# A change to a kernel

A Trainium2 kernel in raw Bass. Each change is traced through the code before it is run; then its result is given, and at the end why.

## The inputs

From the reference program:

~~~python
D_MODEL = 1024
BATCH = 1
SEQ = 512
DEPTH = 2
DEC_BATCH = 1
DEC_SEQ = 64
PAST_LEN = 256
CHUNK = 64
N_MEM = 256
HEAD_DIM = 64
SB_HEADS = 8
SB_WIDTH = SB_HEADS * HEAD_DIM
CONV_WIDTH = 256
CONV_K = 3
HG_HEADS = 4
HG_WIDTH = HG_HEADS * HEAD_DIM
MIX_WIDTH = SB_WIDTH + CONV_WIDTH + HG_WIDTH
MEM_HEADS = 4
MEM_HEAD_DIM = D_MODEL // MEM_HEADS
D_FF = 2816
Q_BLOCK = 128
N_SUBLAYERS = 4
EPS = 1e-6
F_FLOOR = 1e-30
IN_SPLITS = (SB_WIDTH,) * 3 + (CONV_WIDTH,) * 3 + (HG_WIDTH,) * 4
IN_WIDTH = sum(IN_SPLITS)
IN_OFFSETS = tuple(int(o) for o in np.cumsum(IN_SPLITS)[:-1])
kernel_name = "hybrid_stream_sb_conv_hgrn2_step"
_drawn_inputs = setup_inputs
def setup_inputs(seed: int = 0) -> dict:
    key = jax.random.key(seed)
    ks = jax.random.split(key, 32)
    f32 = jnp.float32
    def nrm(k, shape, scale=1.0):
        return jax.random.normal(k, shape, f32) * scale
    def wt(k, shape, fan_in):
        return jax.random.normal(k, shape, f32) * fan_in ** -0.5
    def gain(k, shape):
        return 1.0 + 0.01 * jax.random.normal(k, shape, f32)
    return {
        "x_prompt": nrm(ks[0], (BATCH, SEQ, D_MODEL)),
        "x_sample": nrm(ks[1], (DEC_BATCH, DEC_SEQ, D_MODEL)),
        "mem_prompt": nrm(ks[2], (BATCH, N_MEM, D_MODEL)),
        "cache_sb_k": nrm(ks[3], (DEPTH, DEC_BATCH, PAST_LEN, SB_HEADS, HEAD_DIM)),
        "cache_sb_v": nrm(ks[4], (DEPTH, DEC_BATCH, PAST_LEN, SB_HEADS, HEAD_DIM)),
        "cache_mem_k": nrm(ks[5], (DEPTH, DEC_BATCH, N_MEM, MEM_HEADS, MEM_HEAD_DIM)),
        "cache_mem_v": nrm(ks[6], (DEPTH, DEC_BATCH, N_MEM, MEM_HEADS, MEM_HEAD_DIM)),
        "state_conv": nrm(ks[7], (DEPTH, DEC_BATCH, CONV_K - 1, CONV_WIDTH)),
        "state_hgrn": nrm(ks[8], (DEPTH, DEC_BATCH, HG_HEADS, HEAD_DIM, HEAD_DIM), 0.5),
        "norm_pre": gain(ks[9], (DEPTH, N_SUBLAYERS, D_MODEL)),
        "norm_post": gain(ks[10], (DEPTH, N_SUBLAYERS, D_MODEL)),
        "ffn1_gu": wt(ks[11], (DEPTH, D_MODEL, 2 * D_FF), D_MODEL),
        "ffn1_down": wt(ks[12], (DEPTH, D_FF, D_MODEL), D_FF),
        "w_in": wt(ks[13], (DEPTH, D_MODEL, IN_WIDTH), D_MODEL),
        "conv_w": wt(ks[14], (DEPTH, CONV_K, CONV_WIDTH), CONV_K),
        "hg_lb": nrm(ks[15], (DEPTH, HG_WIDTH), 0.1),
        "hg_norm": gain(ks[16], (DEPTH, HG_WIDTH)),
        "w_out": wt(ks[17], (DEPTH, MIX_WIDTH, D_MODEL), MIX_WIDTH),
        "mem_norm": gain(ks[18], (DEPTH, D_MODEL)),
        "w_mk": wt(ks[19], (DEPTH, D_MODEL, D_MODEL), D_MODEL),
        "w_mv": wt(ks[20], (DEPTH, D_MODEL, D_MODEL), D_MODEL),
        "w_mq": wt(ks[21], (DEPTH, D_MODEL, D_MODEL), D_MODEL),
        "w_mo": wt(ks[22], (DEPTH, D_MODEL, D_MODEL), D_MODEL),
        "ffn2_gu": wt(ks[23], (DEPTH, D_MODEL, 2 * D_FF), D_MODEL),
        "ffn2_down": wt(ks[24], (DEPTH, D_FF, D_MODEL), D_FF),
    }
def setup_inputs(seed=0):
    import zlib
    import numpy as np
    out = dict(_drawn_inputs(seed))
    spreads = {}
    factors = {'norm_post': 3.597, 'hg_norm': 8.0, 'mem_norm': 4.87, 'cache_sb_k': 3.784}
    for name, (base, spread) in spreads.items():
        noise = np.random.default_rng([zlib.crc32(name.encode()), seed]).standard_normal(out[name].shape)
        drawn = base * np.exp(spread * noise) if base else spread * noise
        out[name] = __import__('jax').numpy.asarray(drawn.astype(out[name].dtype))
    for name, factor in factors.items():
        out[name] = (out[name] * factor).astype(out[name].dtype)
    return out
~~~

## The kernel

This version passes the check below. Parts that the changes do not touch are left out, as marked.

~~~python
from contextlib import ExitStack
import concourse.bass as bass
from concourse import mybir
F32 = mybir.dt.float32
F32R = mybir.dt.float32r
BF16 = mybir.dt.bfloat16
U8 = mybir.dt.uint8
ALU = mybir.AluOpType
ACT = mybir.ActivationFunctionType
AX = mybir.AxisListType
P = 128
D = 1024
DEPTH = 2
KD = D // P
SEQ, DEC, PAST, NMEM = 512, 64, 256, 256
T = SEQ + DEC
HT = T // 2
FF = 2816
KF = FF // P
KU = KF // 2
SBH, HD = 8, 64
NCH = SEQ // P
EPS = 1e-6
F_FLOOR = 1e-30
NEG = -1e30
LN_SPLIT = 2.0 ** -60
MH, MHD = 4, 256
Q0, B0, HQ0, K0, C0, HF0, H0, HG0, V0, HI0 = 0, 4, 6, 8, 12, 14, 16, 18, 20, 24
IN_PLACE = ([Q0 + i for i in range(4)] + [K0 + i for i in range(4)] + [V0 + i for i in range(4)]
            + [B0, B0 + 1, C0, C0 + 1, H0, H0 + 1, HQ0, HQ0 + 1, HF0, HF0 + 1, HI0, HI0 + 1, HG0, HG0 + 1])
NIN = len(IN_PLACE)
PHASES = [("F1", 2 * KF, KD), ("D1", 2 * KD, KU), ("IN", NIN, KD), ("OUT", KD, KD), ("MK", KD, KD),
          ("MV", KD, KD), ("MQ", KD, KD), ("MO", KD, KD), ("F2", 2 * KF, KD), ("D2", 2 * KD, KU)]
UNITS = sum(n for _, n, _ in PHASES)
TILES = {"F1": 2 * KF, "D1": KD, "IN": NIN, "OUT": KD, "MK": 0, "MV": 0, "MQ": KD, "MO": KD, "F2": 2 * KF, "D2": KD}
NT = sum(TILES.values())
LEVELS = 8
def unit_base(l, phase):
    names = [p[0] for p in PHASES]
    return l * UNITS + sum(n for _, n, _ in PHASES[:names.index(phase)])
def tile_base(l, phase):
    names = [p[0] for p in PHASES]
    return l * NT + sum(TILES[n] for n in names[:names.index(phase)])
def unit_words(u):
    u %= UNITS
    for _, n, k in PHASES:
        if u < n:
            return k * P
        u -= n
def hybrid_trunk(nc, i, o):
    ctx = ExitStack()
    with ctx:
        def place(name, shape, dt, words):
            return nc.alloc_sbuf_tensor_at(name, shape, dt, offset=16512 + 4 * words)
        x = place("x", [P, KD, T], F32, 0)
        H = KD * T
# ... lines 57 to 59 left out
        G = H + 2 * KD * T
# ... lines 61 to 105 left out
        W = G + 2 * KF * T
# ... lines 107 to 109 left out
        M = W + 6 * KU * P
        sq = place("sq", [P, 2, T], F32, M)
        gt = place("gt", [P, T], F32, M + 2 * T)
        sg = place("sg", [P, T], F32, M + 3 * T)
        ut = place("ut", [P, T], F32, M + 4 * T)
        acc = place("acc", [P, T], F32, M + 5 * T)
        rinv = place("rinv", [P, T], F32, M + 6 * T)
        m0 = M + 7 * T
        cst = place("cst", [P, 5, P], F32, m0)
        lmask = place("lmask", [P, LEVELS, P], U8, m0 + 640)
        par = place("par", [P, 164], F32, m0 + 896)
        small = place("small", [P, 64], F32, m0 + 1064)
        identb = place("identb", [P, P], BF16, m0 + 1136)
        negb = place("negb", [P, P], BF16, m0 + 1200)
        ident, ntri, nones, ones, bones = (cst[:, n, :] for n in range(5))
        eps = small[:, 0:1]
        lbv = small[:, 1:5]
        oml = small[:, 5:9]
        lt = small[:, 9:21]
        mss = small[:, 21:23]
        ebl = small[:, 24:34]
        mx = small[:, 34:42]
        rsum = small[:, 42:50]
        rrec = small[:, 50:58]
        PL = [ctx.enter_context(nc.psum_tensor(f"PL{s}", [P, 2, 512], F32)) for s in range(2)]
        PX = [ctx.enter_context(nc.psum_tensor(f"PX{s}", [P, 2, 512], F32)) for s in range(2)]
        BK = [PX[0][:, 0, :], PX[0][:, 1, :], PX[1][:, 0, :], PX[1][:, 1, :],
              PL[0][:, 0, :], PL[0][:, 1, :], PL[1][:, 0, :], PL[1][:, 1, :]]
        PAIR = [PX[0], PX[1], PL[0], PL[1]]
        def sem(name):
            return ctx.enter_context(nc.semaphore(name))
        cst_l = sem("cst_loaded")
        xin_l = sem("x_loaded")
        w_l = [sem(f"w_loaded{s}") for s in range(2)]
        whi_r, wlo_r = sem("w_hi_ready"), sem("w_lo_ready")
        unit_d = sem("unit_products_done")
        tile_e = sem("psum_tile_emptied")
        mkv_e = sem("memory_tile_emptied")
        sq_r, acc_r, ms_r, rs_r = (sem(n) for n in ("square_ready", "squares_added", "mean_square_ready",
                                                            "root_ready"))
        x_r, hi_r, lo_r, y_r = sem("x_ready"), sem("h_hi_ready"), sem("h_lo_ready"), sem("y_scaled")
        xt_d = sem("x_transposed")
        par_d, par_r = sem("gains_transposed"), sem("gains_ready")
        sg_r, ut_r, pr_r, ahi_r, alo_r = (sem(n) for n in ("silu_ready", "up_ready", "inner_ready",
                                                                 "a_hi_ready", "a_lo_ready"))
        dch, ach, pch = sem("vector_step"), sem("scalar_step"), sem("pool_step")
        cache_l, conv_l = sem("caches_loaded"), sem("conv_state_loaded")
        tp_d, tp_e = sem("token_major_done"), sem("token_major_emptied")
        kout_s = sem("k_rows_stored")
# ... lines 159 to 186 left out
        halves = lambda ap: ap.rearrange("p (h t) -> p h t", h=2)
        POST = {"D1": 0, "OUT": 1, "MO": 2, "D2": 3}
        NU = DEPTH * UNITS
        NXA = NCH + 1
        rows = lambda b: P if b < NCH else DEC
        NJ = 2 + SBH
        tiles_of = lambda job: 3 if job < 2 else NCH
        Z_BASE = [sum(tiles_of(n) for n in range(job)) for job in range(NJ + 1)]
        NZT = Z_BASE[NJ]
        M_END = [sum(1 if n < 2 else NCH for n in range(job + 1)) for job in range(NJ)]
        NMASK = M_END[-1]
        SW = SBH // 2 * DEC
        W_OFF = [0, 512, 896, 1152]
# ... lines 200 to 202 left out
            def view(w):
                return w.rearrange("(k p) m -> p k m", p=P)
            def stream(a, n, kt, src):
                def load(r, s):
                    sp.dma_start(raw[:, s, 0:kt * P].rearrange("p (k m) -> p k m", k=kt), src(r, s)).then_inc(w_l[s], 16)
                first = 0
                if a == 0:
                    load(0, 0)
                    load(0, 1)
                    first = 1
                with sp.Fori(first, n // 2) as r:
                    for s in range(2):
                        sp.wait_ge(wlo_r, r * 2 + (a + s - 1))
                        load(r, s)
# ... lines 217 to 229 left out
        def _(pe):
            mm = nc.tensor.matmul
            def products(s, kt, out, lhs, rhs, first, last):
                n = 0
                for k in range(kt):
                    for a, b in ((0, 0), (0, 1), (1, 0)):
                        m = mm(out, lhs(a, k), rhs(b, k), start=(first and n == 0), stop=(last and n == 3 * kt - 1))
                        n += 1
                return m
            wt = lambda s: (lambda part, k: (w_hi, w_lo)[part][:, s, k * P:(k + 1) * P])
            def unit(u, s, hi, lo, kt=KD, k0=0, first=True, last=True, slot=None, gate=None):
                pe.wait_ge(wlo_r, u + 1)
                slot = s if slot is None else slot
                n = 0
                for k in range(kt):
                    if gate:
                        gate(k)
                    for a, b in ((0, 0), (0, 1), (1, 0)):
                        for h in range(2):
                            m = mm(PL[slot][:, h, 0:HT], wt(s)(a, k), (hi, lo)[b][:, k0 + k, h * HT:(h + 1) * HT],
                                   start=(first and n == 0), stop=(last and n == 3 * kt - 1))
                        n += 1
                m.then_inc(unit_d, 1)
            def mean_square(n):
                pe.wait_ge(acc_r, (KD - 1) * (n + 1))
                if n:
                    pe.wait_ge(rs_r, n)
                for h in range(2):
                    m = mm(PX[0][:, h, 0:HT], ones, acc[:, h * HT:(h + 1) * HT], start=True, stop=True)
                m.then_inc(ms_r, 1)
            def h_gate(pn):
                def gate(k):
                    pe.wait_ge(hi_r, KD * pn + k + 1)
                    pe.wait_ge(lo_r, KD * pn + k + 1)
                return gate
            def ffn(l, pu, pd, pn, f):
                a, t = unit_base(l, pu), tile_base(l, pu)
                for s in range(2):
                    if t + s >= 2:
                        pe.wait_ge(tile_e, t + s - 1)
                    unit(a + s, s, h_hi, h_lo, gate=h_gate(pn) if s == 0 else None)
                    if s == 0:
                        mean_square(2 * pn)
                with pe.Fori(1, KF) as r:
                    for s in range(2):
                        pe.wait_ge(tile_e, r * 2 + (t + s - 1))
                        unit(r * 2 + (a + s), s, h_hi, h_lo)
                b, t = unit_base(l, pd), tile_base(l, pd)
                for m in range(KD):
                    pe.wait_ge(tile_e, t + m - 1)
                    for s in range(2):
                        if m == 0:
                            pe.wait_ge(alo_r, KF * f + (KU if s == 0 else KF))
                            pe.wait_ge(ahi_r, KF * f + (KU if s == 0 else KF))
                        unit(b + 2 * m + s, s, a_hi, a_lo, kt=KU, k0=s * KU, first=(s == 0), last=(s == 1), slot=m % 2)
                mean_square(2 * pn + 1)
            pe.wait_ge(cst_l, 16 * 8)
            nc.tensor.transpose(BK[0][:, 0:P], gst1[:, :], ident)
            nc.tensor.transpose(BK[1][:, 0:36], gst2[0:36, :], cst[0:36, 0, 0:36]).then_inc(par_d, 1)
            pe.wait_ge(xin_l, 32)
            for k in range(KD):
                if k >= 2:
                    pe.wait_ge(x_r, k - 1)
                for b in range(NXA):
                    m = nc.tensor.transpose(PL[k % 2][:, b // NCH, (b % NCH) * P:(b % NCH) * P + rows(b)],
                                            xtok[0:rows(b), b, k * P:(k + 1) * P], cst[0:rows(b), 0, 0:rows(b)])
                m.then_inc(xt_d, 1)
            for l in range(DEPTH):
                if l == 0:
                    pe.wait_ge(x_r, KD)
                ffn(l, "F1", "D1", 4 * l, 2 * l)
                pn = 4 * l + 1
                a, t = unit_base(l, "IN"), tile_base(l, "IN")
                for s in range(2):
                    pe.wait_ge(tile_e, t + s - 1)
                    unit(a + s, s, h_hi, h_lo, gate=h_gate(pn) if s == 0 else None)
                    if s == 0:
                        mean_square(2 * pn)
                with pe.Fori(1, NIN // 2) as r:
                    for s in range(2):
                        pe.wait_ge(tile_e, r * 2 + (t + s - 1))
                        unit(r * 2 + (a + s), s, h_hi, h_lo)
                pe.wait_ge(tile_e, t + NIN)
                pe.wait_ge(cache_l, 32 * (l + 1))
                n = 0
                for kind in range(3):
                    for b in range(NXA):
                        if n >= 4:
# ... lines 318 to 463 left out
                a, t = unit_base(l, "OUT"), tile_base(l, "OUT")
                pn = 4 * l + 1
                pe.wait_ge(avhi_r, NJ * (l + 1))
                pe.wait_ge(avlo_r, NJ * (l + 1))
                pe.wait_ge(mixlo_r, 4 * (l + 1))
                for m in range(KD):
                    pe.wait_ge(tile_e, t + m - 1)
                    unit(a + m, m % 2, mix_hi, mix_lo)
                mean_square(2 * pn + 1)
                pe.wait_ge(mn_r, l + 1)
                for n in range(4):
                    if n >= 2:
                        pe.wait_ge(mlo_r, 4 * l + n - 1)
                    for q in range(2):
                        for b in range(2):
                            m = nc.tensor.transpose(BK[2 + n % 2][:, (2 * q + b) * P:(2 * q + b + 1) * P],
                                                    mtok[:, b, (2 * n + q) * P:(2 * n + q + 1) * P], ident)
                    m.then_inc(mt_d, 1)
                pe.wait_ge(mhi_r, 4 * (l + 1))
# ... lines 483 to 494 left out
                pn = 4 * l + 2
                a, t = unit_base(l, "MQ"), tile_base(l, "MQ")
                pe.wait_ge(mkv_e, 16 * (l + 1))
                for m in range(KD):
                    if m >= 2:
                        pe.wait_ge(tile_e, t + m - 1)
                    unit(a + m, m % 2, h_hi, h_lo, gate=h_gate(pn) if m == 0 else None)
                    if m == 0:
                        mean_square(2 * pn)
                pe.wait_ge(ck_l, 16 * (l + 1))
                for n in range(4):
                    if n >= 2:
                        pe.wait_ge(ck_e, 4 * l + n - 1)
                    for q in range(2):
                        for b in range(2):
                            m = nc.tensor.transpose(BK[2 + n % 2][:, (2 * q + b) * P:(2 * q + b + 1) * P],
                                                    mtok[:, b, (2 * n + q) * P:(2 * n + q + 1) * P], ident)
                    m.then_inc(ck_d, 1)
                pe.wait_ge(ck_e, 4 * (l + 1))
# ... lines 514 to 522 left out
                pe.wait_ge(tile_e, t + KD)
                pe.wait_ge(rs_r, 2 * pn + 1)
                def x_scores(b):
                    nt, c0 = rows(b), b * P
                    if b >= 2:
                        pe.wait_ge(xe_r, 4 * (NXA * l + b - 1))
                    for h in range(MH):
                        for kk in range(2):
                            m = mm(PL[b % 2][0:nt, h // 2, (h % 2) * NMEM:(h % 2 + 1) * NMEM], qx[:, 2 * h + kk, c0:c0 + nt],
                                   (mk_p if b < NCH else mk_s)[:, 2 * h + kk, :], start=(kk == 0), stop=(kk == 1))
                    m.then_inc(xs_d, 1)
                def x_turn(b):
                    nt = rows(b)
                    pe.wait_ge(pn_r, 4 * (NXA * l + b + 1))
                    if b >= 2:
                        pe.wait_ge(pt_e, NXA * l + b - 1)
                    for hc in range(8):
                        m = nc.tensor.transpose(PX[b % 2][:, hc // 4, (hc % 4) * P:(hc % 4) * P + nt],
                                                pr[b % 2][0:nt, hc // 2, (hc % 2) * P:(hc % 2 + 1) * P], cst[0:nt, 0, 0:nt])
                    m.then_inc(pt_d, 1)
# ... lines 543 to 559 left out
                                   start=(c == 0), stop=(c == 1))
                    m.then_inc(xa_d, 1)
                a, t = unit_base(l, "MO"), tile_base(l, "MO")
                pe.wait_ge(xalo_r, 8 * (l + 1))
                for m in range(KD):
                    if m >= 2:
                        pe.wait_ge(tile_e, t + m - 1)
                    unit(a + m, m % 2, xo_hi, xo_lo)
                mean_square(2 * pn + 1)
                ffn(l, "F2", "D2", 4 * l + 3, 2 * l + 1)
            pe.wait_ge(x_r, KD * (4 * DEPTH + 1))
            for n in range(2 * NXA):
                b, half = n // 2, n % 2
                if n >= 4:
                    pe.wait_ge(yt_e, n - 3)
                if n == 0:
                    pe.wait_ge(rs_r, 8 * DEPTH)
                for q in range(4):
                    m = nc.tensor.transpose(BK[n % 4][0:rows(b), q * P:(q + 1) * P], x[:, 4 * half + q, b * P:b * P + rows(b)], ident)
                m.then_inc(yt_d, 1)
        @block.scalar
        def _(act):
            A = nc.scalar.activation
            chain = [0]
            def link(ins):
                chain[0] += 1
                ins.then_inc(ach, 1)
                act.wait_ge(ach, chain[0])
            def split(u, s, words, wait=True):
                act.wait_ge(w_l[s], u * 8 + (16 - 8 * s))
                A(w_hi[:, s, 0:words], raw[:, s, 0:words], ACT.Copy).then_inc(whi_r, 1)
            def step(u, py=None):
                act.wait_ge(unit_d, u)
                if u + 1 < NU:
                    split(u + 1, (u + 1) % 2, unit_words(u + 1))
            def square_to(n, k):
                if k == 0:
                    if n:
                        act.wait_ge(ms_r, n)
                    return acc[:, :]
                c = (KD - 1) * n + k - 1
                if c >= 2:
                    act.wait_ge(acc_r, c - 1)
                return sq[:, c % 2, :]
            def pre_piece(pn, k):
                act.wait_ge(x_r, KD * pn + k + 1)
                l, n = pn // 4, pn % 4
                A(h_hi[:, k, :], x[:, k, :], ACT.Copy, scale=gpre(l, n, k)).then_inc(hi_r, 1)
                A(square_to(2 * pn, k), x[:, k, :], ACT.Square).then_inc(sq_r, 1)
            def root(n):
                act.wait_ge(ms_r, n + 1)
                link(A(halves(rinv[:, :]), PX[0][:, :, 0:HT], ACT.Ln, scale=1.0 / D, bias=eps))
                A(rinv[:, :], rinv[:, :], ACT.Exp, scale=-0.5).then_inc(rs_r, 1)
            def post_square(pn, m):
                A(halves(square_to(2 * pn + 1, m)), PL[m % 2][:, :, 0:HT], ACT.Square).then_inc(sq_r, 1)
            def ffn(l, pu, pd, pn, f):
                a = unit_base(l, pu)
                root(2 * pn)
                nc.scalar.preload_act_table_set("silu_and_others")
                def first(r, words):
                    u = r * 2 + (a + 1)
                    act.wait_ge(unit_d, u)
                    split(u + 1, 0, words)
                    act.wait_ge(tile_e, r * 2 + (tile_base(l, pu) + 1))
                    A(sg[:, :], gt[:, :], ACT.Silu).then_inc(sg_r, 1)
                def second(r, words):
                    u = r * 2 + (a + 2)
                    act.wait_ge(unit_d, u)
                    split(u + 1, 1, words)
                    act.wait_ge(pr_r, r + (KF * f + 1))
                    A(a_hi[:, bass.ds(r, 1), :], ut[:, :].rearrange("p (o t) -> p o t", o=1), ACT.Copy).then_inc(ahi_r, 1)
                with act.Fori(0, KF - 1) as r:
                    first(r, KD * P)
                    second(r, KD * P)
                first(KF - 1, KU * P)
                second(KF - 1, KU * P)
                nc.scalar.preload_act_table_set("natural_log_exp_and_others")
                b = unit_base(l, pd)
                for u in range(b + 1, b + 2 * KD + 1):
                    step(u)
                    if (u - b) % 2 == 0:
                        post_square(pn, (u - b) // 2 - 1)
                act.wait_ge(tile_e, tile_base(l, pd))
                root(2 * pn + 1)
# ... lines 644 to 646 left out
            act.wait_ge(par_r, 3)
            A(lt[:, 2:6], lt[:, 2:6], ACT.Exp).then_inc(par_r, 1)
            for k in range(KD):
                pre_piece(0, k)
            for l in range(DEPTH):
                ffn(l, "F1", "D1", 4 * l, 2 * l)
                pn = 4 * l + 1
                for k in range(KD):
                    pre_piece(pn, k)
                root(2 * pn)
                a = unit_base(l, "IN")
                for u in range(a + 1, a + NIN + 1):
                    step(u)
                for n in range(17):
                    act.wait_ge(tp_d, 17 * l + n + 1)
                    kind, b = n // NXA, n % NXA
                    if n < 15:
                        dst = (ktok, vtok, itok)[kind][0:rows(b), b, :]
                        w = 512 if kind < 2 else 256
                        A(dst, BK[n % 4][0:rows(b), 0:w], ACT.Copy).then_inc(tp_e, 1)
                    else:
                        q = 2 * (n - 15)
                        A(kpast[:, q:q + 2, :], BK[n % 4].rearrange("p (q t) -> p q t", q=2), ACT.Copy).then_inc(tp_e, 1)
                act.wait_ge(cvr, l + 1)
                A(mix_hi[:, 4:6, :], ct[:, :, :], ACT.Copy).then_inc(cvhi, 1)
                hf = proj[:, HF0:HF0 + 2, :]
                act.wait_ge(cvhi, l + 1)
                act.wait_ge(mixlo_r, 4 * l + 2)
                act.wait_ge(mixst_s, 64 * (l + 1))
                A(kf[:, :, :], hf, ACT.Sigmoid, scale=-1.0).then_inc(sig_r, 1)
                A(bT[:, :, :], hf, ACT.Sigmoid).then_inc(sig_r, 1)
                act.wait_ge(f_r, l + 1)
                A(hE[:, :, :], bT[:, :, :], ACT.Ln).then_inc(ln_r, 1)
                A(hQ[:, :, :], hK[:, :, :], ACT.Ln, scale=1.0 / LN_SPLIT).then_inc(ln_r, 1)
                for lev in range(1, LEVELS + 2):
                    if lev == LEVELS:
# ... lines 683 to 685 left out
                    if lev < LEVELS:
                        link(A(hE[:, :, :], hE[:, :, :], ACT.Abs))
                        A(hE[:, :, :], hE[:, :, :], ACT.Exp, scale=-1.0).then_inc(e_r, 1)
                    elif lev == LEVELS:
                        A(hE[:, :, :], bT[:, :, :], ACT.Exp).then_inc(e_r, 1)
                    else:
                        A(hE[:, :, :], hE[:, :, :], ACT.Exp, scale=-1.0).then_inc(e_r, 1)
                for c in range(NXA):
                    act.wait_ge(kt_d, NXA * l + c + 1)
                    A(kotok[0:rows(c), c, :], BK[c % 4][0:rows(c), 0:256], ACT.Copy).then_inc(kt_e, 1)
                for c in range(NXA):
                    act.wait_ge(ho_d, NXA * l + c + 1)
                    A(ot[:, :, c * P:c * P + rows(c)], BK[4 + c % 2][:, 0:256].rearrange("p (j t) -> p j t", j=2)[:, :, 0:rows(c)],
                      ACT.Copy).then_inc(ho_e, 1)
                act.wait_ge(ho_e, NXA * (l + 1))
                act.wait_ge(qk_r, (LEVELS - 1) * (l + 1))
# ... lines 702 to 704 left out
                for j in range(2):
                    A(halves(hQ[:, j, :]), PX[j][:, :, 0:HT], ACT.Sqrt, scale=1.0 / HD, bias=eps).then_inc(ors_r, 1)
                act.wait_ge(kt_d, NXA * (l + 1))
                A(hK[:, :, :], proj[:, HG0:HG0 + 2, :], ACT.Silu).then_inc(ors_r, 1)
                act.wait_ge(hgo_r, l + 1)
                A(mix_hi[:, 6:8, :], ot[:, :, :], ACT.Copy).then_inc(hghi, 1)
                def front(job):
                    bk = BK[4 * (job % 2):4 * (job % 2) + 4]
                    a_ = at_a[job % 2]
                    zb = NZT * l + Z_BASE[job]
                    if job < 2:
# ... lines 716 to 725 left out
                        link(A(own, own, ACT.Exp, scale=-1.0))
                        A(full, full, ACT.Ln, bias=1.0).then_inc(l_r, 1)
                        A(own, own, ACT.Ln, bias=1.0).then_inc(l_r, 1)
                    else:
                        for j in range(NCH):
                            act.wait_ge(z_d, zb + j + 1)
                            link(A(a_[:, W_OFF[j]:W_OFF[j] + SEQ - j * P], bk[j][:, 0:SEQ - j * P], ACT.Abs))
                        link(A(a_[:, 0:1280], a_[:, 0:1280], ACT.Exp, scale=-1.0))
                        A(a_[:, 0:1280], a_[:, 0:1280], ACT.Ln, bias=1.0).then_inc(l_r, 2)
                def back(job):
                    bk = BK[4 * (job % 2):4 * (job % 2) + 4]
                    w = at_w[job % 2]
                    rb = NZT * l + Z_BASE[job]
                    nj = tiles_of(job)
                    for n, j in enumerate(reversed(range(nj))):
                        act.wait_ge(r_d, rb + n + 1)
                        if job < 2:
                            nk = P if j < 2 else DEC
                            A(w[0:nk, j * 512:j * 512 + SW], bk[j][0:nk, 0:SW], ACT.Exp).then_inc(wx_r, 1)
                        else:
                            A(w[:, W_OFF[j]:W_OFF[j] + SEQ - j * P], bk[j][:, 0:SEQ - j * P], ACT.Exp).then_inc(wx_r, 1)
                def evac(job):
                    bk = BK[4 * (job % 2) + 3]
                    act.wait_ge(av_d, NJ * l + job + 1)
                    if job < 2:
                        A(mix_hi[64 * job:64 * job + 64, 0:4, SEQ:T], bk[64 * job:64 * job + 64, 0:256].rearrange("p (q t) -> p q t", q=4), ACT.Copy).then_inc(avhi_r, 1)
                    else:
                        e, p_ = 64 * (job % 2), (job - 2) // 2
                        A(mix_hi[e:e + 64, p_, 0:SEQ], bk[e:e + 64, :], ACT.Copy).then_inc(avhi_r, 1)
                front(0)
                for job in range(NJ):
# ... lines 757 to 766 left out
                act.wait_ge(mss_r, 2 * (l + 1))
                A(mss, mss, ACT.Sqrt, scale=1.0 / D, bias=eps).then_inc(mrs_r, 1)
                for m in range(KD):
                    step(a + m + 1)
# ... lines 771 to 779 left out
                for m in range(2 * KD):
                    if m < KD:
                        pre_piece(pn + 1, m)
                    step(a + m + 1)
                    s = m % 2
                    if m < KD:
                        A(mk_p[:, m, :], PL[s][:, 0, 0:NMEM], ACT.Copy).then_inc(mkv_e, 1)
                    else:
                        A(mvT[:, m - KD, :], PL[s][:, 0, 0:NMEM], ACT.Copy).then_inc(mkv_e, 1)
                pn = 4 * l + 2
                a = unit_base(l, "MQ")
                root(2 * pn)
                for m in range(KD):
                    step(a + m + 1)
                for n in range(4):
                    act.wait_ge(ck_d, 4 * l + n + 1)
                    A(mk_s[:, 2 * n:2 * n + 2, :], BK[2 + n % 2].rearrange("p (q t) -> p q t", q=2), ACT.Copy).then_inc(ck_e, 1)
                for n in range(8):
                    act.wait_ge(kr_d, 8 * l + n + 1)
                    A((mtok if n < 4 else mv_p)[:, n // 2 % 2, (n % 2) * 512:(n % 2 + 1) * 512], BK[2 + n % 2], ACT.Copy).then_inc(kr_e, 1)
                def x_exp(b):
                    nt, c0 = rows(b), 4 * (b % 2)
                    act.wait_ge(mx_r, NXA * l + b + 1)
                    for h in range(MH):
                        A(pr[b % 2][0:nt, h, :], PL[b % 2][0:nt, h // 2, (h % 2) * NMEM:(h % 2 + 1) * NMEM], ACT.Exp,
                          scale=1.0 / 16.0, bias=mx[0:nt, c0 + h:c0 + h + 1], accum_out=rsum[0:nt, c0 + h:c0 + h + 1]).then_inc(xe_r, 1)
                def x_keep(b):
                    nt = rows(b)
                    act.wait_ge(pt_d, NXA * l + b + 1)
                    A(pT[:, :, b * P:b * P + nt], PX[b % 2][:, :, :].rearrange("p a (q t) -> p (a q) t", q=4)[:, :, 0:nt],
                      ACT.Copy).then_inc(pt_e, 1)
                for b in range(NXA):
                    if b >= 2:
# ... lines 813 to 817 left out
                for n in range(8):
                    act.wait_ge(xa_d, 8 * l + n + 1)
                    A(xo_hi[:, n, 0:SEQ], PL[n % 2][:, 0, :], ACT.Copy).then_inc(xahi_r, 1)
                    A(xo_hi[:, n, SEQ:T], PL[n % 2][:, 1, 0:DEC], ACT.Copy).then_inc(xahi_r, 1)
                a = unit_base(l, "MO")
                for m in range(KD):
# ... lines 824 to 833 left out
            for n in range(2 * NXA):
                b, half = n // 2, n % 2
                act.wait_ge(yt_d, n + 1)
                A(xtok[0:rows(b), b, half * 512:(half + 1) * 512], BK[n % 4][0:rows(b), :], ACT.Copy).then_inc(yt_e, 1)
        @block.vector
        def _(v):
            TT, TS, STT = nc.vector.tensor_tensor, nc.vector.tensor_scalar, nc.vector.scalar_tensor_tensor
            chain = [0]
            def link(ins):
                chain[0] += 1
                ins.then_inc(dch, 1)
                v.wait_ge(dch, chain[0])
            f32 = lambda ap: ap.bitcast(F32)
            def split(u, s, words):
                v.wait_ge(whi_r, u + 1)
                TT(w_lo[:, s, 0:words], raw[:, s, 0:words], f32(w_hi[:, s, 0:words]), ALU.subtract).then_inc(wlo_r, 1)
            def step(u):
                v.wait_ge(unit_d, u)
                if u + 1 < NU:
                    split(u + 1, (u + 1) % 2, unit_words(u + 1))
            def h_lo_piece(pn, k):
                v.wait_ge(hi_r, KD * pn + k + 1)
                STT(h_lo[:, k, :], x[:, k, :], gpre(pn // 4, pn % 4, k), f32(h_hi[:, k, :]), ALU.mult, ALU.subtract).then_inc(lo_r, 1)
            def root(n):
                v.wait_ge(rs_r, n + 1)
            def y_tile(l, pn, m):
                v.wait_ge(sq_r, KD * (2 * pn + 1) + m + 1)
                TS(halves(y[:, m, :]), PL[m % 2][:, :, 0:HT], gpost(l, pn % 4, m), None, ALU.mult).then_inc(tile_e, 1)
            def update(pn, k, weight):
                TT(y[:, k, :], y[:, k, :], rinv[:, :], ALU.mult).then_inc(y_r, 1)
                v.wait_ge(y_r, KD * pn + k + 1)
                STT(x[:, k, :], y[:, k, :], weight, x[:, k, :], ALU.mult, ALU.add).then_inc(x_r, 1)
            def ffn(l, pu, pd, pn, f):
                a = unit_base(l, pu)
                root(2 * pn)
                def pair(r, words):
                    v.wait_ge(unit_d, r * 2 + (a + 1))
                    split(r * 2 + (a + 2), 0, words)
                    TT(halves(gt[:, :]), PL[0][:, :, 0:HT], halves(rinv[:, :]), ALU.mult).then_inc(tile_e, 1)
                    v.wait_ge(unit_d, r * 2 + (a + 2))
                    split(r * 2 + (a + 3), 1, words)
                    TT(halves(ut[:, :]), PL[1][:, :, 0:HT], halves(rinv[:, :]), ALU.mult).then_inc(tile_e, 1)
                    v.wait_ge(tile_e, r * 2 + (tile_base(l, pu) + 2))
                    v.wait_ge(sg_r, r + (KF * f + 1))
                    TT(ut[:, :], ut[:, :], sg[:, :], ALU.mult).then_inc(pr_r, 1)
                    v.wait_ge(ahi_r, r + (KF * f + 1))
                    o1 = "p (o t) -> p o t"
                    TT(a_lo[:, bass.ds(r, 1), :], ut[:, :].rearrange(o1, o=1), f32(a_hi[:, bass.ds(r, 1), :]), ALU.subtract).then_inc(alo_r, 1)
                with v.Fori(0, KF - 1) as r:
                    pair(r, KD * P)
                pair(KF - 1, KU * P)
                b = unit_base(l, pd)
                for u in range(b + 1, b + 2 * KD + 1):
                    step(u)
                    if (u - b) % 2 == 0:
                        y_tile(l, pn, (u - b) // 2 - 1)
                root(2 * pn + 1)
            nc.vector.memset(eps, EPS).then_inc(dch, 1)
            chain[0] += 1
            v.wait_ge(dch, chain[0])
# ... lines 894 to 920 left out
            for l in range(DEPTH):
# ... lines 922 to 959 left out
                link(TS(hK[:, :, :], bT[:, :, :], LN_SPLIT, None, ALU.min))
                TS(bT[:, :, :], bT[:, :, :], LN_SPLIT, None, ALU.max).then_inc(f_r, 1)
                v.wait_ge(ln_r, 2 * (l + 1))
                link(TT(hE[:, :, :], hE[:, :, :], hQ[:, :, :], ALU.add))
# ... lines 964 to 970 left out
                def keep(lev):
                    for c in range(NXA if lev < LEVELS - 1 else NCH):
                        v.wait_ge(sc_d, (5 * LEVELS - 1) * l + n[0] + 1)
                        nt = rows(c)
                        nc.vector.copy_predicated(
                            sacc[0:nt, c * 512:c * 512 + 4 * nt].rearrange("p (e j t) -> p e j t", e=2, j=2),
                            lmask[0:nt, lev:lev + 1, 0:nt].rearrange("p (a o) t -> p a o t", a=1).broadcast_to([nt, 2, 2, nt]),
                            PAIR[n[0] % 4][0:nt, :, 0:2 * nt].rearrange("p e (j t) -> p e j t", j=2)).then_inc(sc_e, 1)
                        n[0] += 1
                        v.wait_ge(sc_e, (5 * LEVELS - 1) * l + n[0])
                q_, k_ = proj[:, HQ0:HQ0 + 2, :], kf[:, :, :]
                ec = (LEVELS + 1) * l
                for lev in range(1, LEVELS):
                    w = 1 << lev
                    if lev < LEVELS - 1:
                        bb = bT[:, :, :].rearrange("p c (n w) -> p (c n) w", w=w)
                        TT(hE[:, :, :].rearrange("p c (n w) -> p (c n) w", w=w), bb,
                           bb[:, :, w // 2 - 1:w // 2].broadcast_to([P, 2 * T // w, w]), ALU.subtract).then_inc(e_in, 1)
                    else:
                        for c in range(2):
# ... lines 991 to 1015 left out
                for c in range(NXA):
# ... lines 1017 to 1020 left out
                    else:
                        st = st_p if c < NCH else st_s
                        v.wait_ge(ho_d, NXA * l + c + 1)
                        link(STT(st[:, 0, :], st[:, 0, :], ebl[:, c:c + 1], sbk[:, 0:64], ALU.mult, ALU.add))
                        STT(st[:, 1, :], st[:, 1, :], ebl[:, 5 + c:6 + c], sbk[:, 64:128], ALU.mult, ALU.add).then_inc(hs_r, 1)
                    v.wait_ge(hs_r, NXA * l + c + 1)
                v.wait_ge(ors_r, 3 * (l + 1))
# ... lines 1028 to 1035 left out
                def softplus(job):
# ... lines 1037 to 1041 left out
                    for j in range(tiles_of(job)):
                        if job < 2:
                            nk = P if j < 2 else DEC
                            STT(s_[0:nk, j * 512:j * 512 + SW], bk[j][0:nk, 0:SW], 0.0, a_[0:nk, j * 512:j * 512 + SW],
                                ALU.max, ALU.add).then_inc(sp_r, 1)
                        else:
                            c0, n_ = W_OFF[j], SEQ - j * P
                            STT(s_[:, c0:c0 + n_], bk[j][:, 0:n_], 0.0, a_[:, c0:c0 + n_], ALU.max, ALU.add).then_inc(sp_r, 1)
                def evac(job):
                    bk = BK[4 * (job % 2) + 3]
                    v.wait_ge(avhi_r, NJ * l + job + 1)
                    if job < 2:
                        r_ = slice(64 * job, 64 * job + 64)
                        TT(mix_lo[r_, 0:4, SEQ:T], bk[r_, 0:256].rearrange("p (q t) -> p q t", q=4), f32(mix_hi[r_, 0:4, SEQ:T]),
                           ALU.subtract).then_inc(avlo_r, 1)
                    else:
                        e, p_ = 64 * (job % 2), (job - 2) // 2
                        TT(mix_lo[e:e + 64, p_, 0:SEQ], bk[e:e + 64, :], f32(mix_hi[e:e + 64, p_, 0:SEQ]), ALU.subtract).then_inc(avlo_r, 1)
# ... lines 1060 to 1090 left out
                for m in range(KD):
                    step(a + m + 1)
                    if m == 0:
                        root(2 * pn)
                    TT(halves(qx[:, m, :]), PL[m % 2][:, :, 0:HT], halves(rinv[:, :]), ALU.mult).then_inc(tile_e, 1)
                def x_max(b):
                    nt, c0 = rows(b), 4 * (b % 2)
                    v.wait_ge(xs_d, NXA * l + b + 1)
                    link(nc.vector.tensor_reduce(mx[0:nt, c0:c0 + 4],
                                                 PL[b % 2][0:nt, :, :].rearrange("p a (q n) -> p (a q) n", q=2), AX.X, ALU.max))
                    TS(mx[0:nt, c0:c0 + 4], mx[0:nt, c0:c0 + 4], -1.0 / 16.0, None, ALU.mult).then_inc(mx_r, 1)
                def x_norm(b):
                    nt, c0 = rows(b), 4 * (b % 2)
                    v.wait_ge(xe_r, 4 * (NXA * l + b + 1))
                    link(nc.vector.reciprocal(rrec[0:nt, c0:c0 + 4], rsum[0:nt, c0:c0 + 4]))
                    for h in range(MH):
                        TS(pr[b % 2][0:nt, h, :], pr[b % 2][0:nt, h, :], rrec[0:nt, c0 + h:c0 + h + 1], None, ALU.mult).then_inc(pn_r, 1)
                x_max(0)
                for b in range(NXA):
# ... lines 1110 to 1135 left out
            def add_squares(n):
                for k in range(1, KD):
                    c = (KD - 1) * n + k - 1
                    pool.wait_ge(sq_r, KD * n + k + 1)
                    if k > 1:
                        pool.wait_ge(acc_r, c)
                    nc.gpsimd.tensor_tensor(acc[:, :], acc[:, :], sq[:, c % 2, :], ALU.add).then_inc(acc_r, 1)
# ... lines 1143 to 1179 left out
                def mask(buf, job, done):
                    if job < 2:
                        ap = buf[0:DEC, 1024:1024 + SW].rearrange("p (h t) -> p h t", t=DEC)
                        nc.gpsimd.affine_select(out=ap, in_=ap, compare_op=ALU.is_gt, fill=0.0, base=0,
                                                pattern=[[0, SBH // 2], [1, DEC]], channel_multiplier=-1).then_inc(done, 1)
                        return
                    for c in W_OFF:
                        nc.gpsimd.affine_select(out=buf[:, c:c + P], in_=buf[:, c:c + P], compare_op=ALU.is_gt, fill=0.0,
                                                base=0, pattern=[[1, P]], channel_multiplier=-1).then_inc(done, 1)
# ... lines 1189 to 1224 left out
_INS = ["x_prompt", "x_sample", "mem_prompt", "cache_sb_k", "cache_sb_v", "cache_mem_k", "cache_mem_v", "state_conv",
        "state_hgrn", "norm_pre", "norm_post", "ffn1_gu", "ffn1_down", "w_in", "conv_w", "hg_lb", "hg_norm", "w_out",
        "mem_norm", "w_mk", "w_mv", "w_mq", "w_mo", "ffn2_gu", "ffn2_down"]
_OUTS = [("y_p", (1, SEQ, D)), ("y_s", (1, DEC, D)),
# ... lines 1229 to 1233 left out
def constants():
    import numpy as np
    s, t = np.arange(P)[:, None], np.arange(P)[None, :]
    cf = np.stack([s == t, -1.0 * (s >= t), -np.ones((P, P)), np.ones((P, P)), s // 64 == t // 64]).astype(np.float32)
    lm = np.stack([s == t] + [((s ^ t) >> (n - 1) == 1) & (t > s) for n in range(1, LEVELS)]
                  + [NEG * (t <= s)]).astype(np.float32)
    return cf, lm
def kernel(**inputs):
# ... lines 1242 to 1249 left out
    for name, a in given.items():
        arrays[f"in_{name}_dram"] = a
        ins[name] = nc.dram_tensor(f"in_{name}_dram", a.shape, _mybir.dt.from_np(a.dtype), kind="ExternalInput").ap()
    for n, (name, shape) in enumerate(_OUTS):
        outs[name] = nc.dram_tensor(f"out_{n}_dram", shape, _mybir.dt.from_np(_np.dtype("float32")), kind="ExternalOutput").ap()
# ... lines 1255 to 1258 left out
~~~

## The check

Each version is built for the chip and then run in the instruction-level simulator with its race detector on. The run must end, and the outputs must be finite and agree with the reference within bounds. A version can fail by a data race, a semaphore race, a deadlock, NaN or inf, wrong values, a read of memory that it has not written, or a refusal by the build. The simulator fills memory that was never written with NaN and refuses most reads of bytes that still belong to an earlier tile.

## Change 1, to the kernel above

~~~diff
--- before.py
+++ after.py
@@ -118,19 +118,20 @@
         cst = place("cst", [P, 5, P], F32, m0)
         lmask = place("lmask", [P, LEVELS, P], U8, m0 + 640)
         par = place("par", [P, 164], F32, m0 + 896)
-        small = place("small", [P, 64], F32, m0 + 1064)
-        identb = place("identb", [P, P], BF16, m0 + 1136)
-        negb = place("negb", [P, P], BF16, m0 + 1200)
+        small = place("small", [P, 80], F32, m0 + 1064)
+        identb = place("identb", [P, P], BF16, m0 + 1144)
+        negb = place("negb", [P, P], BF16, m0 + 1208)
         ident, ntri, nones, ones, bones = (cst[:, n, :] for n in range(5))
         eps = small[:, 0:1]
         lbv = small[:, 1:5]
         oml = small[:, 5:9]
         lt = small[:, 9:21]
         mss = small[:, 21:23]
+        mtk, rtok, ntk = small[:, 34:39], small[:, 39:44], small[:, 44:49]
         ebl = small[:, 24:34]
-        mx = small[:, 34:42]
-        rsum = small[:, 42:50]
-        rrec = small[:, 50:58]
+        mx = small[:, 49:57]
+        rsum = small[:, 57:65]
+        rrec = small[:, 65:73]
         PL = [ctx.enter_context(nc.psum_tensor(f"PL{s}", [P, 2, 512], F32)) for s in range(2)]
         PX = [ctx.enter_context(nc.psum_tensor(f"PX{s}", [P, 2, 512], F32)) for s in range(2)]
         BK = [PX[0][:, 0, :], PX[0][:, 1, :], PX[1][:, 0, :], PX[1][:, 1, :],
@@ -145,8 +146,8 @@
         unit_d = sem("unit_products_done")
         tile_e = sem("psum_tile_emptied")
         mkv_e = sem("memory_tile_emptied")
-        sq_r, acc_r, ms_r, rs_r = (sem(n) for n in ("square_ready", "squares_added", "mean_square_ready",
-                                                            "root_ready"))
+        sq_r, acc_r, ms_r, rs_r, mt_r, y0_r, rt_r, bc_d = (sem(n) for n in ("square_ready", "squares_added", "mean_square_ready",
+                                                            "rinv_ready", "mean_squares_by_token", "root_estimated", "root_refined", "rinv_spread"))
         x_r, hi_r, lo_r, y_r = sem("x_ready"), sem("h_hi_ready"), sem("h_lo_ready"), sem("y_scaled")
         xt_d = sem("x_transposed")
         par_d, par_r = sem("gains_transposed"), sem("gains_ready")
@@ -254,9 +255,16 @@
                 pe.wait_ge(acc_r, (KD - 1) * (n + 1))
                 if n:
                     pe.wait_ge(rs_r, n)
-                for h in range(2):
-                    m = mm(PX[0][:, h, 0:HT], ones, acc[:, h * HT:(h + 1) * HT], start=True, stop=True)
+                for b in range(NXA):
+                    m = mm(PX[0][0:rows(b), 1, 504 + b:505 + b], acc[:, b * P:b * P + rows(b)], ones[:, 0:1], start=(b == 0), stop=True,
+                           skip_group_check=True)
                 m.then_inc(ms_r, 1)
+            def spread(n):
+                pe.wait_ge(rt_r, n + 1)
+                for b in range(NXA):
+                    m = mm(PX[0][:, b // NCH, (b % NCH) * P:(b % NCH) * P + rows(b)], rtok[0:rows(b), b:b + 1].broadcast_to([rows(b), P]),
+                           cst[0:rows(b), 0, 0:rows(b)], start=True, stop=True, skip_group_check=True)
+                m.then_inc(bc_d, 1)
             def h_gate(pn):
                 def gate(k):
                     pe.wait_ge(hi_r, KD * pn + k + 1)
@@ -270,6 +278,8 @@
                     unit(a + s, s, h_hi, h_lo, gate=h_gate(pn) if s == 0 else None)
                     if s == 0:
                         mean_square(2 * pn)
+                    else:
+                        spread(2 * pn)
                 with pe.Fori(1, KF) as r:
                     for s in range(2):
                         pe.wait_ge(tile_e, r * 2 + (t + s - 1))
@@ -283,6 +293,7 @@
                             pe.wait_ge(ahi_r, KF * f + (KU if s == 0 else KF))
                         unit(b + 2 * m + s, s, a_hi, a_lo, kt=KU, k0=s * KU, first=(s == 0), last=(s == 1), slot=m % 2)
                 mean_square(2 * pn + 1)
+                spread(2 * pn + 1)
             pe.wait_ge(cst_l, 16 * 8)
             nc.tensor.transpose(BK[0][:, 0:P], gst1[:, :], ident)
             nc.tensor.transpose(BK[1][:, 0:36], gst2[0:36, :], cst[0:36, 0, 0:36]).then_inc(par_d, 1)
@@ -305,6 +316,8 @@
                     unit(a + s, s, h_hi, h_lo, gate=h_gate(pn) if s == 0 else None)
                     if s == 0:
                         mean_square(2 * pn)
+                    else:
+                        spread(2 * pn)
                 with pe.Fori(1, NIN // 2) as r:
                     for s in range(2):
                         pe.wait_ge(tile_e, r * 2 + (t + s - 1))
@@ -470,6 +483,7 @@
                     pe.wait_ge(tile_e, t + m - 1)
                     unit(a + m, m % 2, mix_hi, mix_lo)
                 mean_square(2 * pn + 1)
+                spread(2 * pn + 1)
                 pe.wait_ge(mn_r, l + 1)
                 for n in range(4):
                     if n >= 2:
@@ -501,6 +515,8 @@
                     unit(a + m, m % 2, h_hi, h_lo, gate=h_gate(pn) if m == 0 else None)
                     if m == 0:
                         mean_square(2 * pn)
+                    if m == 1:
+                        spread(2 * pn)
                 pe.wait_ge(ck_l, 16 * (l + 1))
                 for n in range(4):
                     if n >= 2:
@@ -566,6 +582,7 @@
                         pe.wait_ge(tile_e, t + m - 1)
                     unit(a + m, m % 2, xo_hi, xo_lo)
                 mean_square(2 * pn + 1)
+                spread(2 * pn + 1)
                 ffn(l, "F2", "D2", 4 * l + 3, 2 * l + 1)
             pe.wait_ge(x_r, KD * (4 * DEPTH + 1))
             for n in range(2 * NXA):
@@ -607,9 +624,11 @@
                 A(h_hi[:, k, :], x[:, k, :], ACT.Copy, scale=gpre(l, n, k)).then_inc(hi_r, 1)
                 A(square_to(2 * pn, k), x[:, k, :], ACT.Square).then_inc(sq_r, 1)
             def root(n):
-                act.wait_ge(ms_r, n + 1)
-                link(A(halves(rinv[:, :]), PX[0][:, :, 0:HT], ACT.Ln, scale=1.0 / D, bias=eps))
-                A(rinv[:, :], rinv[:, :], ACT.Exp, scale=-0.5).then_inc(rs_r, 1)
+                act.wait_ge(mt_r, n + 1)
+                link(A(rtok, mtk, ACT.Ln))
+                A(rtok, rtok, ACT.Exp, scale=-0.5).then_inc(y0_r, 1)
+                act.wait_ge(bc_d, n + 1)
+                A(rinv[:, :], PX[0][:, :, :].rearrange("p h t -> p (h t)")[:, 0:T], ACT.Copy).then_inc(rs_r, 1)
             def post_square(pn, m):
                 A(halves(square_to(2 * pn + 1, m)), PL[m % 2][:, :, 0:HT], ACT.Square).then_inc(sq_r, 1)
             def ffn(l, pu, pd, pn, f):
@@ -855,6 +874,13 @@
                 v.wait_ge(hi_r, KD * pn + k + 1)
                 STT(h_lo[:, k, :], x[:, k, :], gpre(pn // 4, pn % 4, k), f32(h_hi[:, k, :]), ALU.mult, ALU.subtract).then_inc(lo_r, 1)
             def root(n):
+                v.wait_ge(ms_r, n + 1)
+                TS(mtk, PX[0][:, 1, 504:504 + NXA], 1.0 / D, EPS, ALU.mult, ALU.add).then_inc(mt_r, 1)
+                v.wait_ge(y0_r, n + 1)
+                link(TT(ntk, rtok, rtok, ALU.mult))
+                link(TT(ntk, ntk, mtk, ALU.mult))
+                link(TS(ntk, ntk, -0.5, 1.5, ALU.mult, ALU.add))
+                TT(rtok, rtok, ntk, ALU.mult).then_inc(rt_r, 1)
                 v.wait_ge(rs_r, n + 1)
             def y_tile(l, pn, m):
                 v.wait_ge(sq_r, KD * (2 * pn + 1) + m + 1)
~~~

### Trace

1. The hunks, in order.
 - `small` grows from 64 to 80 words, and `identb` and `negb` move by 8 words. New names are `mtk` 34:39, `rtok` 39:44 and `ntk` 44:49. `mx`, `rsum` and `rrec` move to 49:57, 57:65 and 65:73.
 - Semaphores `mt_r`, `y0_r`, `rt_r`, `bc_d` are added.
 - `mean_square` writes five columns, 504..508, of PX[0] bank 1. The new `spread` writes PX[0] bank 0 whole and bank 1 columns 0:64.
 - PE calls `spread` after unit a+1 in both ffn calls, IN and MQ, and after each post `mean_square`.
 - Scalar `root` waits `mt_r`, writes `rtok`, waits `bc_d`, then copies PX[0] to `rinv`.
 - Vector `root` waits `ms_r`, writes `mtk`, waits `y0_r`, does one Newton step, raises `rt_r`, then waits `rs_r`.

2. Space. H = 8*576 = 4608, G = 4608+9216 = 13824, W = 13824+25344 = 39168, M = 39168+8448 = 47616, m0 = 47616+4032 = 51648. `negb` ends at m0+1208+64 = 52920 words, which is 16512+211680 = 228192 bytes. The limit is 224 KiB = 229376 bytes, so 1184 bytes remain. `small` ends at m0+1144, exactly where `identb` starts. Within `small`, `ebl` ends at 34 and `rrec` at 73, with no overlap.

3. Accumulation bits in `mean_square`. The b=0 matmul has `start=True` and M=128, so it clears bank 1 over all four quadrants. b=1..3 write columns 505..507 without start, find clear bits and overwrite. b=4 writes column 508, which is also clear. The Trainium skill's PSUM page describes exactly this idiom of disjoint columns, with the first start only on the first matmul. Each column is a single matmul over K=128, so the sums are right. Output element (t, b) is the sum over partitions of `acc[:, b*P+t]`, which is the token's sum of squares.

4. Arithmetic in `spread`. lhsT is `rtok[0:rows, b]` broadcast to [rows, 128] and rhs is the identity. Output (m, t) is the sum over k of rtok[k,b]*I[k,t] = rtok[t,b], so every partition gets the row. The column positions are b*128 over the flattened banks, with b=4 at 512..575, and the scalar copy takes 0:576 of the flattened view. Bank 0 is restarted for each b, but each block is a single matmul and nothing accumulates. Bank 1's start at b=4 clears only bits, and only after the vector has read 504:509, because `rt_r` follows that read. These values agree with the layout.

5. Which partitions of the five columns are written? The writer is `PX[0][0:rows(b), 1, 504 + b:505 + b]`. For b=0..3 rows is 128, and for b=4 `rows(4)` = DEC = 64. Column 508 is therefore written on partitions 0..63 only. The reader is `TS(mtk, PX[0][:, 1, 504:504 + NXA], ...)`, which takes all 128 partitions and columns 504..508. That includes column 508 on partitions 64..127.

6. Has anything written those words before n=0? The printed PE work before it is the transpose to `BK[0][:, 0:P]`, the transpose to `BK[1][:, 0:36]`, the x transposes into PL, and unit 0 into PL[0]. BK[1] is PX[0] bank 1, and only its columns 0:36 are touched. `spread(0)` comes later, and touches only 0:64 of that bank. No printed vector or scalar write goes to PX before root(0). Left-out start-up lines could not be checked, but the transposes are the only printed use of BK[1] before then. So the first vector `root(0)` reads 64 words of PSUM that were never written, and the simulator holds NaN there.

7. Does the value matter later? `mtk[64:128, 4]` would become NaN if the read were let through. The scalar Ln and Exp run over all partitions of `rtok` and would carry NaN, as would the vector steps on `ntk`. `spread` for b=4 takes `rtok[0:64, 4:5]`, so these words never reach `rinv`. The outputs would stay finite, but the read of unwritten memory remains.

8. Newton values elsewhere. With y0 near m^-0.5, the code forms y0*(1.5 - 0.5*m*y0*y0), the correct step. EPS is added before the scalar Ln. The two PSUM accesses are by vector and scalar, which may read there, and `mtk` is SBUF. Each same-engine dependency goes through `link` or a semaphore: `link` on Ln, `y0_r` waited by vector, `rt_r` by PE. Reuse of `mtk` for the next n needs scalar's Ln finished, and `y0_r` covers it.

9. Ordering in the first ffn. PE does unit a, `mean_square(0)`, unit a+1, `spread(0)`. Unit a+1 needs `wlo_r` >= a+2, split before the phase. Vector calls `root(2 * pn)` before any `pair`, and scalar calls `root(2 * pn)` first. The chain ms_r, mt_r, y0_r, rt_r, bc_d, rs_r moves forward, so this place closes. After D1 both engines have done all steps before root(1), and it also closes.

10. Ordering in MQ. Scalar prints `root(2 * pn)` and then `step(a + m + 1)`. Vector prints `step(a + m + 1)` and then, at m=0, `root(2 * pn)`. Can both proceed? Vector's step(a+1) runs split(a+2), which waits `whi_r` >= a+3. The last MV step, step(a), left `whi_r` at a+2. The missing increment is in scalar's step(a+1), behind scalar's root, which now waits `mt_r` >= 2*pn+1. That is raised only in vector's root, behind vector's step(a+1). The cycle is closed on every schedule. The old scalar root waited only `ms_r` from PE. The IN phase on vector is left out, so the same question there cannot be settled.

11. Weighing. Two faults are certain. The read of column 508 on partitions 64..127 comes at root(0), in the first sublayer of layer 0. The cycle in MQ comes much later in that layer. If the check let the unwritten read through, because its values are unused, the run would stop in MQ at the latest. A report of NaN at the same instruction is another possible wording of the first fault. The forecast is a failure by a read of never-written PSUM, with deadlock next in rank.

Verdict before the run: it reads memory that it has not written, or goes out of bounds (chance of passing: 2 in 100).

### Result

The version read memory that it had not written, or went out of bounds.

~~~text
RuntimeError: Attempt to read data for psum tensor PX0 (id: 3) accessed memory that's partially uninitialized
~~~

## Trying a fix

Steps 5 and 6 found it: PX0 in the message is PX[0], whose bank 1 column 508 lacks partitions 64..127 when vector `root(0)` reads it. Column 508 needs 128 written rows. Step 10's MQ cycle needs scalar's first step before its root; IN likely shares it.

~~~diff
--- before.py
+++ after.py
@@ -257,5 +257,6 @@
                     pe.wait_ge(rs_r, n)
                 for b in range(NXA):
-                    m = mm(PX[0][0:rows(b), 1, 504 + b:505 + b], acc[:, b * P:b * P + rows(b)], ones[:, 0:1], start=(b == 0), stop=True,
+                    c0 = min(b * P, T - P)
+                    m = mm(PX[0][:, 1, 504 + b:505 + b], acc[:, c0:c0 + P], ones[:, 0:1], start=(b == 0), stop=True,
                            skip_group_check=True)
                 m.then_inc(ms_r, 1)
@@ -263,6 +264,6 @@
                 pe.wait_ge(rt_r, n + 1)
                 for b in range(NXA):
-                    m = mm(PX[0][:, b // NCH, (b % NCH) * P:(b % NCH) * P + rows(b)], rtok[0:rows(b), b:b + 1].broadcast_to([rows(b), P]),
-                           cst[0:rows(b), 0, 0:rows(b)], start=True, stop=True, skip_group_check=True)
+                    m = mm(PX[0][:, b // NCH, (b % NCH) * P:(b % NCH) * P + rows(b)], rtok[:, b:b + 1].broadcast_to([P, P]),
+                           cst[:, 0, P - rows(b):P], start=True, stop=True, skip_group_check=True)
                 m.then_inc(bc_d, 1)
             def h_gate(pn):
@@ -673,8 +674,9 @@
                 for k in range(KD):
                     pre_piece(pn, k)
-                root(2 * pn)
                 a = unit_base(l, "IN")
                 for u in range(a + 1, a + NIN + 1):
                     step(u)
+                    if u == a + 1:
+                        root(2 * pn)
                 for n in range(17):
                     act.wait_ge(tp_d, 17 * l + n + 1)
@@ -808,7 +810,8 @@
                 pn = 4 * l + 2
                 a = unit_base(l, "MQ")
-                root(2 * pn)
                 for m in range(KD):
                     step(a + m + 1)
+                    if m == 0:
+                        root(2 * pn)
                 for n in range(4):
                     act.wait_ge(ck_d, 4 * l + n + 1)
~~~

Column 508 now holds tokens 448..575 on all 128 partitions, and identity columns 64..127 pick tokens 512..575 back out, so every word read is written and finite. Scalar's first step supplies `whi_r` = a+3 before its root, which suits vector in either order. The remaining risk is the left-out root order in OUT and MO, where `spread` now holds PE, and semaphore order there; passing is likelier than not. Chance of passing: 70 in 100.

The patched version passed the check.

The run confirms that the patched version no longer reads unwritten words and ends without a deadlock; it was not run on a chip. The patch cures the fault and keeps the whole change. It gives up only the place of scalar's `root` before the first weight split in IN and MQ. The IN hunk is a guess at vector's left-out lines, and neither reordering was tested alone. By the printed order, calling vector's `root` before its first `step` in MQ would break that cycle as well, so moving scalar's `root` is not the only cure; that was not run.

## Why change 1 failed

The deciding rule is the check's own: a vector instruction's read of memory that was never written is refused, whether or not its value is used. Before the change, `mean_square` wrote `PX[0][:, h, 0:HT]` on every partition and scalar read that same range.

For this fault only the checker objects. By the failing code a chip would read whatever the bank holds there, and those words never reach `rinv`. The cycle of step 10 is another matter: its waits cannot be met on a chip either. Neither was run on a chip.

The trace in hindsight. The forecast was right. Step 5 decided it by setting written partitions against read ones, and step 6 placed the first such read. Step 6 rests partly on left-out start-up lines, and the result supports it. Step 9 assumes the first weight splits of layer 0, which are also left out. The NaN of step 7 was not shown by a run.

Step 10's cycle in MQ holds on recount: vector's `step(a + 1)` needs `whi_r` >= a + 3, scalar stopped at a + 2, and scalar `root` waits for `mt_r`. The failing run stopped before it. The patched version lacks it, since scalar there calls `root(2 * pn)` after the step at m = 0. Whether IN had the same cycle stays open, because vector's lines are left out; the patched version's pass shows only that the new order ends. The stop that step 11 names may therefore come earlier than MQ, in IN, whose lines are partly left out.

To carry over. When the blocks that fill a tile differ in size, compare the partitions and columns written so far with those that each reader takes, even where some of the values go unused. When a one-way wait becomes an exchange between two engines, check each engine's order around it for a cycle.
